# A change to a kernel

A Trainium2 kernel in Tile. Each change is traced through the code before it is run; then its result is given, and at the end why.

## The inputs

From the reference program:

~~~python
D_MODEL = 2048
BATCH = 1
SEQ = 256
DEPTH = 1
HEAD_DIM = 64
FOX_HEADS = D_MODEL // (2 * HEAD_DIM)
SWA_Q_HEADS = D_MODEL // (2 * HEAD_DIM)
SWA_KV_HEADS = SWA_Q_HEADS // 4
D_MIX = (FOX_HEADS + SWA_Q_HEADS) * HEAD_DIM
WINDOW = 128
SWA_BLOCK = WINDOW
Q_BLOCK = 128
D_FF = 5632
ROPE_THETA = 10000.0
EPS = 1e-6
SPLIT_SIZES = (
    FOX_HEADS * HEAD_DIM,
    FOX_HEADS * HEAD_DIM,
    FOX_HEADS * HEAD_DIM,
    FOX_HEADS,
    SWA_Q_HEADS * HEAD_DIM,
    SWA_KV_HEADS * HEAD_DIM,
    SWA_KV_HEADS * HEAD_DIM,
)
D_IN_PROJ = sum(SPLIT_SIZES)
SPLIT_POINTS = tuple(int(v) for v in np.cumsum(SPLIT_SIZES)[:-1])
kernel_name = "hybrid_fox_swa_sink_macaron"
_drawn_inputs = setup_inputs
def setup_inputs(seed: int = 0) -> dict:
    key = jax.random.key(seed)
    ks = jax.random.split(key, 24)
    f32 = jnp.float32
    def w(k, shape, fan_in):
        return jax.random.normal(k, shape, f32) * (fan_in ** -0.5)
    def gain(k, shape):
        return 1.0 + 0.02 * jax.random.normal(k, shape, f32)
    x = jax.random.normal(ks[0], (BATCH, SEQ, D_MODEL), f32)
    positions = jnp.broadcast_to(jnp.arange(SEQ, dtype=jnp.int32), (BATCH, SEQ))
    return {
        "x": x,
        "positions": positions,
        "norm_ffn1_g": gain(ks[1], (DEPTH, D_MODEL)),
        "ffn1_w_gate": w(ks[2], (DEPTH, D_MODEL, D_FF), D_MODEL),
        "ffn1_w_up": w(ks[3], (DEPTH, D_MODEL, D_FF), D_MODEL),
        "ffn1_w_down": w(ks[4], (DEPTH, D_FF, D_MODEL), D_FF),
        "norm_mix_g": gain(ks[5], (DEPTH, D_MODEL)),
        "w_in": w(ks[6], (DEPTH, D_MODEL, D_IN_PROJ), D_MODEL),
        "b_forget": 0.1 * jax.random.normal(ks[7], (DEPTH, FOX_HEADS), f32),
        "fox_q_norm_g": gain(ks[8], (DEPTH, HEAD_DIM)),
        "fox_k_norm_g": gain(ks[9], (DEPTH, HEAD_DIM)),
        "swa_q_norm_g": gain(ks[10], (DEPTH, HEAD_DIM)),
        "swa_k_norm_g": gain(ks[11], (DEPTH, HEAD_DIM)),
        "swa_sinks": 0.5 * jax.random.normal(ks[12], (DEPTH, SWA_Q_HEADS), f32),
        "out_norm_fox_g": gain(ks[13], (DEPTH, FOX_HEADS * HEAD_DIM)),
        "out_norm_swa_g": gain(ks[14], (DEPTH, SWA_Q_HEADS * HEAD_DIM)),
        "w_out": w(ks[15], (DEPTH, D_MIX, D_MODEL), D_MIX),
        "norm_ffn2_g": gain(ks[16], (DEPTH, D_MODEL)),
        "ffn2_w_gate": w(ks[17], (DEPTH, D_MODEL, D_FF), D_MODEL),
        "ffn2_w_up": w(ks[18], (DEPTH, D_MODEL, D_FF), D_MODEL),
        "ffn2_w_down": w(ks[19], (DEPTH, D_FF, D_MODEL), D_FF),
    }
def setup_inputs(seed=0):
    import zlib
    import numpy as np
    out = dict(_drawn_inputs(seed))
    spreads = {}
    factors = {'norm_ffn1_g': 5.153,
     'b_forget': 3.38,
     'fox_q_norm_g': 8.0,
     'fox_k_norm_g': 8.0,
     'swa_q_norm_g': 5.567,
     'swa_k_norm_g': 6.031,
     'swa_sinks': 41.767,
     'out_norm_fox_g': 112.254,
     'out_norm_swa_g': 117.55,
     'norm_ffn2_g': 29.043}
    for name, (base, spread) in spreads.items():
        noise = np.random.default_rng([zlib.crc32(name.encode()), seed]).standard_normal(out[name].shape)
        drawn = base * np.exp(spread * noise) if base else spread * noise
        out[name] = __import__('jax').numpy.asarray(drawn.astype(out[name].dtype))
    for name, factor in factors.items():
        out[name] = (out[name] * factor).astype(out[name].dtype)
    return out
~~~

## The kernel

This version passes the check below.

~~~python
from contextlib import ExitStack, nullcontext
import numpy as np
import concourse.bass as bass
import concourse.tile as tile
from concourse import mybir
from concourse._compat import with_exitstack
F32 = mybir.dt.float32
F32R = mybir.dt.float32r
I32 = mybir.dt.int32
BF16 = mybir.dt.bfloat16
AF = mybir.ActivationFunctionType
ALU = mybir.AluOpType
AX = mybir.AxisListType
P = 128
D = 2048
SEQ = 256
NT = SEQ // P
KD = D // P
FF = 5632
KF = FF // P
HD = 64
NH = 16
NKV = 4
EPS = 1e-6
WARM = 10
NSW = 16 + NH * HD + 2 * NKV * HD
SWC = NSW // 4
NEG = -3.0e38
REUSE = "tile"
MANUAL = {mybir.EngineType.DVE, mybir.EngineType.Activation, mybir.EngineType.SP}
NX = (2, 2, 2)
NB = FF // 512
UNITS = ["D" * 8, "DDSDSSDD"] + ["DSDSDSSD"] * (NB - 2)
FORMS = ((0, 1), (0, 2), (0, 3), (0, 4))
PLAN = [("U", 0)] + [x for b in range(1, NB) for x in (("U", b), ("D", (b - 1,)))][:-1] + [("D", (NB - 2, NB - 1))]
ADDER = "dve"
NSTAGE = 2
C_ID, C_ONE, C_TRI, C_MSK, C_INVF = 0, 128, 256, 384, 896
C_END = 928
V_G1, V_GM, V_G2, V_GF, V_GS = 0, 16, 32, 48, 56
V_BF, V_SINK, V_SQ, V_SK, V_FQ, V_FK = 64, 80, 96, 160, 224, 225
V_END = 226
TWO_PI = 2.0 * np.pi
INV_2PI = float(np.float32(1.0 / TWO_PI))
RND = 1.5 * 2.0**23
def _short(x, bits):
    m, e = np.frexp(x)
    return float(np.ldexp(np.round(np.ldexp(m, bits)), e - bits))
P1 = _short(TWO_PI, 12)
P2 = _short(TWO_PI - P1, 12)
P3 = float(np.float32(TWO_PI - P1 - P2))
def _residue(x):
    r = x - TWO_PI * np.round(x / TWO_PI)
    a = _short(r, 12)
    return a, float(np.float32(r - a))
Q1A, Q1B = _residue(2.0**9)
Q2A, Q2B = _residue(2.0**20)
@with_exitstack
def hybrid_layer(ctx: ExitStack, tc: tile.TileContext, a: dict, out: bass.AP):
    nc = tc.nc
    keep = ctx.enter_context(tc.tile_pool(name="keep", bufs=1))
    sp = ctx.enter_context(tc.tile_pool(name="sp", bufs=1))
    hold = ctx.enter_context(tc.tile_pool(name="hold", bufs=1))
    ring = ctx.enter_context(tc.tile_pool(name="ring", bufs=1))
    ps = ctx.enter_context(tc.tile_pool(name="ps", bufs=2, space=bass.MemoryType.PSUM))
    def keep_ring(name, dt):
        return [ring.tile([P, 2048], dt, name="%s%d" % (name, i)) for i in range(2)]
    def acc_pair():
        return [ps.tile([P, 512], F32, tag="acc", name="acc", bufs=6) for _ in range(NT)]
    def small_ps():
        return ps.tile([P, 512], F32, tag="sm", name="sm", bufs=2)
    def score_ps():
        return ps.tile([P, 512], F32, tag="acc", name="sc", bufs=6)
    SLOT = 2048
    rings = [keep_ring("raw", F32), keep_ring("whi", F32R), keep_ring("wlo", F32R)]
    extra = [[], [], []]
    turn = [0, 0, 0]
    def slot(i):
        slots = rings[i] + extra[i]
        turn[i] = (turn[i] + 1) % len(slots)
        return slots[turn[i]]
    half = [0]
    def weights(src):
        n = src.shape[1] // 2
        at = half[0] = (half[0] + 1) % 4
        raw, hi, lo = (r[at // 2][:, at % 2 * 1024 : at % 2 * 1024 + 1024] for r in rings)
        if n % 512:
            raw, hi, lo = (t.rearrange("p (k n) -> p k n", k=2)[:, :, :n] for t in (raw, hi, lo))
            src = src.rearrange("p (k n) -> p k n", k=2)
        nc.sync.dma_start(raw, src)
        parts(hi, lo, raw)
        return tuple(r[at // 2][:, at % 2 * 1024 : at % 2 * 1024 + 1024] for r in rings[1:])
    def parts(hi, lo, src):
        nc.scalar.copy(hi, src)
        nc.vector.tensor_tensor(out=lo, in0=src, in1=hi.bitcast(F32), op=ALU.subtract)
    def cols_of(t):
        return [t[:, i * 512 : i * 512 + 512] for i in range(t.shape[1] // 512)]
    def load(src, pieces=1):
        raw = slot(0)
        n = SLOT // pieces
        for i in range(pieces):
            nc.sync.dma_start(raw[:, i * n : i * n + n], src[:, i * n : i * n + n])
        return raw
    def prepare(kind, raw, pieces=1):
        hi, lo = slot(1), slot(2)
        if kind == "D":
            n = SLOT // pieces
            for i in range(pieces):
                m = slice(i * n, i * n + n)
                parts(hi[:, m], lo[:, m], raw[:, m])
            return list(zip(cols_of(hi), cols_of(lo)))
        sums, hs, ls = slot(0), slot(1), slot(2)
        tt = nc.vector.tensor_tensor
        nc.scalar.copy(hi[:, :1536], raw[:, :1536])
        tt(
            out=sums[:, :1024].rearrange("p (j n) -> p j n", j=2),
            in0=raw.rearrange("p (j n) -> p j n", j=4)[:, 0:3:2, :],
            in1=raw[:, 1536:2048].unsqueeze(1).broadcast_to([P, 2, 512]), op=ALU.add,
        )
        nc.scalar.copy(hs[:, :1024], sums[:, :1024])
        tt(out=sums[:, 1024:1536], in0=sums[:, 0:512], in1=raw[:, 1024:1536], op=ALU.add)
        tt(out=sums[:, 1536:2048], in0=sums[:, 1024:1536], in1=raw[:, 512:1024], op=ALU.add)
        nc.scalar.copy(hs[:, 1024:], sums[:, 1024:])
        tt(out=lo[:, :1536], in0=raw[:, :1536], in1=hi[:, :1536].bitcast(F32), op=ALU.subtract)
        tt(out=ls, in0=sums, in1=hs.bitcast(F32), op=ALU.subtract)
        return list(zip(cols_of(hi)[:3], cols_of(lo)[:3])) + list(zip(cols_of(hs), cols_of(ls)))
    def pipeline(steps):
        free, n = len(rings[1]) + len(extra[1]), 0
        turn[:] = [-1] * 3
        for step in [None] + steps:
            if step is not None:
                step["mm"](step["w"])
                free += step["need"]
                for f in step["after"]:
                    f()
            while n < len(steps) and steps[n]["need"] <= free:
                nxt = steps[n]
                nxt["w"] = nxt["prep"]()
                free -= nxt["need"]
                n += 1
            for f in step["late"] if step is not None else ():
                f()
    cst = keep.tile([P, C_END], F32, name="cst")
    vec = keep.tile([P, 256], F32, name="vec")
    pos = keep.tile([P, NT], I32, name="pos")
    hold.tile([P, 214], F32, name="pad")
    h = hold.tile([P, NT, D], F32, name="h")
    ident = cst[:, C_ID : C_ID + P]
    ones = cst[:, C_ONE : C_ONE + P]
    tri = cst[:, C_TRI : C_TRI + P]
    m_swa = cst[:, C_MSK : C_MSK + SEQ]
    m_fox = cst[:, C_MSK + SEQ : C_MSK + 2 * SEQ]
    m_caus = m_fox[:, P:SEQ]
    nc.scalar.dma_start(vec[:, :V_END], a["vec"])
    def half_u(i):
        return hold.tile([P, 8, 2, SEQ], F32R, tag="u%d" % i, name="u%d" % i, bufs=1)
    def new_u():
        halves = [half_u(0), half_u(1)]
        return lambda k: halves[k // 8][:, k % 8]
    def tiles_of(t):
        return lambda k: t[:, k]
    def mean_rsqrt(pool, ssq, n, width, tag):
        x = pool.tile([P, n], F32, tag=tag + "x", name=tag + "x")
        y = pool.tile([P, n], F32, tag=tag + "y", name=tag + "y")
        t = pool.tile([P, n], F32, tag=tag + "t", name=tag + "t")
        nc.vector.tensor_scalar(
            out=x, in0=ssq, scalar1=1.0 / width, scalar2=EPS, op0=ALU.mult, op1=ALU.add
        )
        nc.vector.tensor_scalar(
            out=t.bitcast(I32), in0=x.bitcast(I32), scalar1=1, scalar2=None,
            op0=ALU.logical_shift_right,
        )
        nc.vector.tensor_scalar(
            out=y.bitcast(I32), in0=t.bitcast(I32), scalar1=-1.0, scalar2=float(0x5F3759DF),
            op0=ALU.mult, op1=ALU.add,
        )
        for _ in range(3):
            nc.vector.tensor_tensor(out=t, in0=y, in1=y, op=ALU.mult)
            nc.vector.scalar_tensor_tensor(
                out=t, in0=t, scalar=-0.5, in1=x, op0=ALU.mult, op1=ALU.mult
            )
            nc.vector.scalar_tensor_tensor(
                out=y, in0=t, scalar=1.5, in1=y, op0=ALU.add, op1=ALU.mult
            )
        return y
    def split_scaled(dst, src, gain):
        nc.scalar.mul(dst[:, 0, :], src, gain)
        nc.vector.scalar_tensor_tensor(
            out=dst[:, 1, :], in0=src, scalar=gain, in1=dst[:, 0, :].bitcast(F32),
            op0=ALU.mult, op1=ALU.subtract,
        )
    def add_squares(ssq, src, first):
        if first:
            nc.scalar.activation(ssq, src, AF.Square)
            return
        sq = sp.tile([P, 2, SEQ], F32, tag="sqh", name="sqh", bufs=2)
        nc.scalar.activation(sq, src, AF.Square)
        nc.gpsimd.tensor_tensor(out=ssq, in0=ssq, in1=sq, op=ALU.add)
    def rstd_tokens(ssq, width, tag):
        pb = small_ps()
        for t in range(NT):
            for i in range(2):
                nc.tensor.matmul(
                    pb[:, t : t + 1], lhsT=ssq[:, i, t * P : (t + 1) * P], rhs=ones[:, 0:1],
                    start=(i == 0), stop=(i == 1),
                )
        return mean_rsqrt(sp, pb[:, :NT], NT, width, tag)
    def mm3(o, shi, slo, mhi, mlo, start, stop):
        nc.tensor.matmul(o, lhsT=shi, rhs=mhi, start=start, stop=False)
        nc.tensor.matmul(o, lhsT=shi, rhs=mlo, start=False, stop=False)
        nc.tensor.matmul(o, lhsT=slo, rhs=mhi, start=False, stop=stop)
    def token_major(acc, u, nk, src_w, width=512, then=()):
        for kg in range(nk // 2):
            with tc.high_priority():
                hi, lo = weights(src_w[kg])
            for k, t in [(k, t) for k in range(2) for t in range(NT)]:
                kk = kg * 2 + k
                m = slice(k * 512, k * 512 + width)
                ts_ = slice(t * P, (t + 1) * P)
                mm3(
                    acc[t][:, :width], u(kk)[:, 0, ts_], u(kk)[:, 1, ts_], hi[:, m], lo[:, m],
                    start=(kk == 0), stop=(kk == nk - 1),
                )
            if kg == 1:
                for f in then:
                    f()
    def into_rows(src, c, finish):
        for i in range(2):
            bt = small_ps()
            for j in range(2):
                for t in range(NT):
                    m = slice((2 * i + j) * P, (2 * i + j + 1) * P)
                    nc.tensor.transpose(bt[:, j * SEQ + t * P : j * SEQ + (t + 1) * P], src[:, t, m], ident)
            finish(4 * c + 2 * i, bt.rearrange("p (j t) -> p j t", j=2))
    def group(kind, p, st, form, R, Q, wts, first, last, edge):
        def stat(k, t):
            a = st(k)
            return a[:, 0, t * P : (t + 1) * P], a[:, 1, t * P : (t + 1) * P]
        k = 2 * p
        if kind == "D":
            order = [(i, t) for i in range(4) for t in range(NT)]
            if last:
                order.sort(key=lambda it: it[1])
            for i, t in order:
                j = i // 2
                kk = k + (0, 1, 1, 0)[i]
                mm3(
                    R[t][j], *stat(kk, t), *wts[i],
                    start=first and i % 2 == 0, stop=last and i % 2 == 1,
                )
            return
        fm = [(form[:, i, 0, :], form[:, i, 1, :]) for i in range(4)]
        for bank, sh, i, own in (
            (Q[0], stat(k, 0), 0, True), (R[0][0], stat(k + 1, 0), 1, False), (R[0][1], fm[0], 2, False),
            (Q[1], fm[3], 3, True), (Q[3], fm[2], 4, True), (Q[2], fm[1], 5, True),
            (R[1][0], stat(k + 1, 1), 6, False),
        ):
            mm3(bank, *sh, *wts[i], start=own and edge[0], stop=own and edge[1])
    def block(kinds, ids, st, forms, prep, after, R, Q):
        steps, count, ns = [], {"S": 0, "D": 0}, kinds.count("S")
        for n, kind in enumerate(kinds):
            p = ids[kind][count[kind]]
            count[kind] += 1
            def mm(wts, n=n, kind=kind, p=p, edge=(count["S"] == 1, count["S"] == ns)):
                if n == 0:
                    R.extend(acc_pair() for _ in range(NT))
                if kind == "S" and not Q:
                    Q.extend(acc_pair() + [small_ps(), small_ps()])
                group(kind, p, st, forms.get(p), R, Q, wts, n == 0, n == len(kinds) - 1, edge)
            then = list(after.get(n, ()))
            if kind == "S" and count["S"] == ns:
                then += after["sums"]
            if n == len(kinds) - 1:
                then += after["end"]
            steps.append({
                "late": after.get(("late", n), ()), "need": 2 if kind == "S" else 1, "mm": mm, "after": then,
                "prep": lambda kind=kind, p=p: prep(kind, p),
            })
        return steps
    def mix(r, x):
        a11, a12, a21, a22 = r[:, 0, :P], r[:, 1, :P], r[:, 0, P:], r[:, 1, P:]
        for o_, in0, in1 in (
            (x[:, 3], a21, a22), (x[:, 1], x[:, 3], a11), (x[:, 2], a11, a21),
        ):
            nc.vector.tensor_tensor(out=o_, in0=in0, in1=in1, op=ALU.subtract)
        nc.vector.tensor_tensor(out=x[:, 0], in0=x[:, 1], in1=a12, op=ALU.add)
    def mix_parts(x, ax):
        parts(ax[:, :, 0, :], ax[:, :, 1, :], x)
    def mix_tiles():
        return (
            sp.tile([P, 2, SEQ], F32, tag="sqh", name="r", bufs=2),
            sp.tile([P, 4, P], F32, tag="sqh", name="x", bufs=2),
        )
    def ffn(pool, u, rm, wgu, wd, first=None, done=None, out=None):
        fu = {p: pool.tile([P, 4, 2, P], F32R, name="fu%d" % p) for p in range(len(FORMS))}
        stt, tt = nc.vector.scalar_tensor_tensor, nc.vector.tensor_tensor
        steps, pend, rows, rms, held = [], [], {}, [rm], {}
        def flush():
            while pend:
                pend.pop(0)()
        def split_into(b):
            def f(k, v):
                if k == 0:
                    rows[b] = pool.tile([P, 4, 2, SEQ], F32R, tag="hT", name="hT", bufs=2)
                hs = rows[b][:, k : k + 2, :, :]
                nc.scalar.copy(hs[:, :, 0, :], v)
                tt(out=hs[:, :, 1, :], in0=v, in1=hs[:, :, 0, :].bitcast(F32), op=ALU.subtract)
            return f
        def sums_of(p):
            r, held[p] = mix_tiles()
            for j in range(2):
                v = u(2 * p + j)
                tt(out=r[:, j], in0=v[:, 0, :].bitcast(F32), in1=v[:, 1, :].bitcast(F32), op=ALU.add)
            mix(r, held[p])
        def unit(b):
            kinds = UNITS[b]
            ns = kinds.count("S")
            R, Q, got = [], [], {}
            def sums():
                s = got["s"] = pool.tile([P, NT, 512], F32, tag="s", name="s", bufs=1)
                x = sp.tile([P, 512], F32, tag="sqh", name="x", bufs=2)
                y = sp.tile([P, 512], F32, tag="sqh", name="y", bufs=2)
                got["up"] = (y, x)
                nc.scalar.copy(s[:, 0, :], Q[0])
                tt(out=x, in0=Q[2], in1=s[:, 0, :], op=ALU.add)
                tt(out=y, in0=Q[1], in1=x, op=ALU.subtract)
                tt(out=s[:, 1, :], in0=Q[3], in1=x, op=ALU.add)
                tt(out=x, in0=Q[1], in1=s[:, 1, :], op=ALU.subtract)
            def end():
                rm = rms[-1]
                if not got:
                    got["s"] = pool.tile([P, NT, 512], F32, tag="s", name="s", bufs=1)
                s = got["s"]
                up = got.get("up")
                for t in range(NT):
                    if up:
                        tt(out=s[:, t, :], in0=R[t][0], in1=s[:, t, :], op=ALU.add)
                    nc.scalar.activation(s[:, t, :], s[:, t, :] if up else R[t][0], AF.Silu, scale=rm[:, t : t + 1])
                    if up:
                        tt(out=up[t], in0=R[t][1], in1=up[t], op=ALU.add)
                for t in range(NT):
                    stt(
                        out=s[:, t, :], in0=up[t] if up else R[t][1], scalar=rm[:, t : t + 1], in1=s[:, t, :],
                        op0=ALU.mult, op1=ALU.mult,
                    )
                pend.append(lambda: into_rows(s, 0, split_into(b)))
            after = {1: [flush], "sums": [sums], "end": [end]}
            for p, (b_, n) in enumerate(FORMS):
                if b_ == b:
                    after.setdefault(n, []).append(lambda p=p: sums_of(p))
                    after.setdefault(("late", n), []).append(lambda p=p: mix_parts(held[p], fu[p]))
            prep = lambda kind, p: prepare(kind, load(wgu[b][p]))
            if b == 0 and first is not None:
                prep = first[0]
                for c in range(4):
                    after.setdefault(min(3 + c, 5), []).append(lambda c=c: first[1](c))
                after.setdefault(6, []).append(lambda: rms.append(first[2]()))
            return block(kinds, {"S": range(ns), "D": range(ns, 8)}, u, fu, prep, after, R, Q)
        def down(blocks, final):
            steps = []
            for cp in range(2):
                R = []
                def end(R=R, cp=cp):
                    c0 = 2 * cp * 512
                    for t in range(NT):
                        if ADDER == "dma" and not final:
                            st = pool.tile([P, 1024], F32, tag="st", name="st", bufs=NSTAGE)
                            for j in range(2):
                                nc.scalar.mul(st[:, j * 512 : j * 512 + 512], R[t][j], 0.5)
                            nc.gpsimd.dma_start(h[:, t, c0 : c0 + 1024], st, accum_op=ALU.add)
                            continue
                        for j in range(2):
                            last = out is not None and final and cp == 1 and (t, j) == (1, 1)
                            for a0, n in ((0, 256), (256, 256)) if last else ((0, 512),):
                                c = c0 + j * 512 + a0
                                o_ = h[:, t, c : c + n]
                                stt(out=o_, in0=R[t][j][:, a0 : a0 + n], scalar=0.5, in1=o_, op0=ALU.mult, op1=ALU.add)
                                if out is not None and final:
                                    q = nc.gpsimd if cp == 0 else nc.scalar if a0 else nc.sync
                                    q.dma_start(out[:, t, c : c + n], o_)
                    if final and done is not None:
                        pend.extend(f for j in range(2) for f in done(2 * cp + j))
                steps += block(
                    "D" * (2 * len(blocks)), {"D": range(2 * len(blocks))},
                    lambda k: rows[blocks[k // 4]][:, k % 4], {},
                    lambda kind, p, cp=cp: prepare(kind, load(wd[cp][2 * blocks[p // 2] + p % 2])),
                    {1: [flush], "end": [end]}, R, [],
                )
            return steps
        for n, (what, arg) in enumerate(PLAN):
            steps += unit(arg) if what == "U" else down(arg, n == len(PLAN) - 1)
        with tc.manual_schedule(engines=MANUAL) if MANUAL else nullcontext():
            pipeline(steps)
        return pend
    def residual(c, acc, scale):
        cs = slice(c * 512, (c + 1) * 512)
        for t in range(NT):
            sc = scale if isinstance(scale, float) else scale[:, t : t + 1]
            nc.vector.scalar_tensor_tensor(
                out=h[:, t, cs], in0=acc[t], scalar=sc, in1=h[:, t, cs], op0=ALU.mult, op1=ALU.add
            )
    def squares(ssq, c, pool=None):
        for t in range(NT):
            if pool is None:
                sq = sp.tile([P, 512], F32, tag="sqh", name="sqh", bufs=2)
            else:
                sq = pool.tile([P, NT, 512], F32, tag="s", name="sq", bufs=1)[:, 0]
            nc.scalar.activation(sq, h[:, t, c * 512 : (c + 1) * 512], AF.Square, accum_out=ssq[:, t, c : c + 1])
    def next_u(u, ssq, gcol, c):
        cs = slice(c * 512, (c + 1) * 512)
        squares(ssq, c)
        def finish(k, v):
            for j in range(2):
                split_scaled(u(k + j), v[:, j, :], vec[:, gcol + k + j : gcol + k + j + 1])
        return lambda: into_rows(h[:, :, cs], c, finish)
    def rstd_blocks(ssq, tag):
        tot = sp.tile([P, NT], F32, tag=tag + "s", name=tag + "s")
        nc.vector.tensor_reduce(out=tot, in_=ssq, axis=AX.X, op=ALU.add)
        return mean_rsqrt(sp, tot, NT, D, tag)
    u1 = new_u()
    with tc.tile_pool(name="f1", bufs=1) as fp:
        for i, (nm, dt) in enumerate((("rawx", F32), ("whix", F32R), ("wlox", F32R))):
            extra[i] = [fp.tile([P, 2048], dt, name=nm + str(j)) for j in range(NX[i])]
        xs = [fp.tile([P, 4, 2, SEQ], F32, tag="hT", name="xs%d" % i, bufs=2) for i in range(2)]
        zero = fp.tile([P, 512], BF16, tag="s", name="zero", bufs=1)
        nc.vector.memset(zero, 0.0)
        nc.scalar.mul(zero[:, 0:2], zero[:, 2:4], 1.0)
        warm = small_ps()
        for i in range(WARM):
            nc.tensor.matmul(warm, lhsT=zero[:, 0:P], rhs=zero, start=True, stop=True)
        def early(kind, p):
            xc = xs[p // 4][:, p % 4]
            nc.sync.dma_start(xc, a["xT"][p])
            for j in range(2):
                k = 2 * p + j
                split_scaled(u1(k), xc[:, j, :], vec[:, V_G1 + k : V_G1 + k + 1])
            w = prepare("D", load(a["wgu1"][0][p], (4, 2)[p] if p < 2 else 1), (4, 2)[p] if p < 2 else 1)
            if 3 <= p < 7:
                cs = slice((p - 3) * 512, (p - 2) * 512)
                nc.sync.dma_start(h[:, :, cs], a["x"].rearrange("t p d -> p t d")[:, :, cs])
            if p == 7:
                nc.sync.dma_start(cst, a["cst"])
                nc.sync.dma_start(pos, a["pos"])
            return w
        ss1 = sp.tile([P, NT, 4], F32, tag="ssb", name="ss1", bufs=2)
        um = new_u()
        ssm = sp.tile([P, NT, 4], F32, tag="ssb", name="ssm", bufs=2)
        then = ffn(
            fp, u1, None, a["wgu1"], a["wd1"], (early, lambda c: squares(ss1, c, fp), lambda: rstd_blocks(ss1, "rm")), lambda c: [next_u(um, ssm, V_GM, c)],
        )
    extra = [[], [], []]
    rm = rstd_blocks(ssm, "rm")
    with tc.tile_pool(name="mix", bufs=1) as mp:
        ap_ = mp
        n2 = NT * 32
        pf = ap_.tile([P, 32], F32, name="pf")[:, :NT]
        nc.vector.tensor_copy(pf, pos)
        ang = ap_.tile([P, NT, 32], F32, name="ang")
        invf = cst[:, C_INVF : C_INVF + 32]
        for t in range(NT):
            nc.vector.tensor_scalar_mul(ang[:, t, :], invf, pf[:, t : t + 1])
        ang = ang.rearrange("p t j -> p (t j)")
        part = ap_.tile([P, 3, n2], F32, tag="sq", name="part")
        cnt = ap_.tile([P, 2, n2], F32, tag="pr", name="cnt", bufs=2)
        tmp = ap_.tile([P, 3, n2], F32, tag="qp", name="tmp", bufs=2)
        def rounded(dst, src, magic, scale=1.0):
            nc.vector.tensor_scalar(out=dst, in0=src, scalar1=scale, scalar2=magic, op0=ALU.mult, op1=ALU.add)
            nc.vector.tensor_scalar(out=dst, in0=dst, scalar1=-magic, scalar2=None, op0=ALU.add)
        def reduced(x, k):
            rounded(k, x, RND, INV_2PI)
            for c in (P1, P2, P3):
                nc.vector.scalar_tensor_tensor(out=x, in0=k, scalar=-c, in1=x, op0=ALU.mult, op1=ALU.add)
        rounded(tmp[:, 0, :], ang, RND * 2.0**20)
        rounded(tmp[:, 1, :], ang, RND * 2.0**9)
        nc.vector.tensor_tensor(out=part[:, 0, :], in0=ang, in1=tmp[:, 1, :], op=ALU.subtract)
        nc.vector.tensor_tensor(out=tmp[:, 1, :], in0=tmp[:, 1, :], in1=tmp[:, 0, :], op=ALU.subtract)
        nc.vector.tensor_scalar_mul(cnt[:, 0, :], tmp[:, 1, :], 2.0**-9)
        nc.vector.tensor_scalar_mul(cnt[:, 1, :], tmp[:, 0, :], 2.0**-20)
        nc.vector.tensor_scalar_mul(part[:, 1, :], cnt[:, 0, :], Q1A)
        nc.vector.tensor_scalar_mul(part[:, 2, :], cnt[:, 1, :], Q2A)
        reduced(part, tmp)
        red = part[:, 0, :]
        for i in (1, 2):
            nc.vector.tensor_tensor(out=red, in0=red, in1=part[:, i, :], op=ALU.add)
        for i, q in ((0, Q1B), (1, Q2B)):
            nc.vector.scalar_tensor_tensor(
                out=red, in0=cnt[:, i, :], scalar=q, in1=red, op0=ALU.mult, op1=ALU.add
            )
        reduced(red, tmp[:, 0, :])
        pi_in = 3.1415925
        nc.vector.tensor_scalar(out=red, in0=red, scalar1=pi_in, scalar2=-pi_in, op0=ALU.min, op1=ALU.max)
        nc.vector.scalar_tensor_tensor(
            out=part[:, 1, :], in0=red, scalar=-1.0, in1=red, op0=ALU.mult, op1=ALU.max
        )
        nc.vector.tensor_scalar(
            out=part[:, 1, :], in0=part[:, 1, :], scalar1=-1.0, scalar2=float(np.pi / 2), op0=ALU.mult, op1=ALU.add
        )
        trig = ap_.tile([P, 2, NT, 32], F32, name="trig")
        nc.scalar.activation(trig.rearrange("p s t j -> p s (t j)"), part[:, 0:2, :], AF.Sin)
        sin_, cos_ = trig[:, 0], trig[:, 1]
        def rope_tables(name, gcol):
            g = vec[:, gcol : gcol + HD]
            ga = g[:, 0:32].unsqueeze(1).broadcast_to([P, NT, 32])
            gb = g[:, 32:64].unsqueeze(1).broadcast_to([P, NT, 32])
            tb = ap_.tile([P, 4, NT, 32], F32, name=name)
            for i, (x, y) in enumerate(((cos_, ga), (sin_, gb), (cos_, gb), (sin_, ga))):
                nc.vector.tensor_tensor(out=tb[:, i], in0=x, in1=y, op=ALU.mult)
            return tb
        tq = rope_tables("tq", V_SQ)
        tk = rope_tables("tk", V_SK)
        nsink = ap_.tile([P, 32], F32, name="nsink")[:, :NH]
        nc.vector.tensor_scalar_mul(nsink, vec[:, V_SINK : V_SINK + NH], -1.0)
        def softmax_pv(scores, mask, vals, dst, nsk=None, paired=False):
            s0 = ap_.tile([P, 4, P], F32, tag="s0", name="s0", bufs=2)
            s1_ = ap_.tile([P, 4, SEQ], F32, tag="s1", name="s1", bufs=2)
            if paired:
                bs = [score_ps() for _ in range(2)]
                for g in range(2):
                    for b in range(2):
                        scores(2 * b + g, 0, bs[b][:, g * P : (g + 1) * P])
                for b in range(2):
                    nc.vector.tensor_tensor(
                        out=s0[:, 2 * b : 2 * b + 2, :], in0=bs[b][:, : 2 * P].rearrange("p (j k) -> p j k", j=2),
                        in1=m_caus.unsqueeze(1).broadcast_to([P, 2, P]), op=ALU.add,
                    )
                bs = [score_ps() for _ in range(2)]
                for g in range(2):
                    for b in range(2):
                        scores(2 * b + g, 1, bs[b][:, g * SEQ : (g + 1) * SEQ])
            else:
                b0 = score_ps()
                for j in range(4):
                    scores(j, 0, b0[:, j * P : (j + 1) * P])
                nc.vector.tensor_tensor(
                    out=s0, in0=b0.rearrange("p (j k) -> p j k", j=4),
                    in1=m_caus.unsqueeze(1).broadcast_to([P, 4, P]), op=ALU.add,
                )
            for jj in range(2):
                if paired:
                    b1 = bs[jj]
                else:
                    b1 = score_ps()
                    for j in range(2):
                        scores(2 * jj + j, 1, b1[:, j * SEQ : (j + 1) * SEQ])
                nc.vector.tensor_tensor(
                    out=s1_[:, 2 * jj : 2 * jj + 2, :], in0=b1.rearrange("p (j k) -> p j k", j=2),
                    in1=mask.unsqueeze(1).broadcast_to([P, 2, SEQ]), op=ALU.add,
                )
            nm = ap_.tile([P, 2, 4], F32, tag="nm", name="nm", bufs=3)
            for i, s in ((0, s0), (1, s1_)):
                nc.vector.tensor_reduce(out=nm[:, i, :], in_=s, axis=AX.X, op=ALU.max, negate=True)
            den = ap_.tile([P, 2, 4], F32, tag="den", name="den", bufs=3)
            if nsk is not None:
                nb = nsk.unsqueeze(1).broadcast_to([P, 2, 2, 2])
                by4 = lambda x: x.rearrange("p i (b g) -> p i b g", b=2)
                nc.vector.tensor_tensor(out=by4(nm), in0=by4(nm), in1=nb, op=ALU.min)
            for i, s in ((0, s0), (1, s1_)):
                for j in range(4):
                    nc.scalar.activation(
                        s[:, j, :], s[:, j, :], AF.Exp, bias=nm[:, i, j : j + 1],
                        accum_out=den[:, i, j : j + 1],
                    )
            if nsk is not None:
                es = ap_.tile([P, 2, 4], F32, tag="es", name="es", bufs=3)
                nc.vector.tensor_tensor(out=by4(es), in0=by4(nm), in1=nb, op=ALU.subtract)
                nc.scalar.activation(es, es, AF.Exp)
                nc.vector.tensor_tensor(out=den, in0=den, in1=es, op=ALU.add)
            rd = ap_.tile([P, 2, 4], F32, tag="rd", name="rd", bufs=3)
            nc.vector.reciprocal(rd, den)
            for i, s in ((0, s0), (1, s1_)):
                for j in range(4):
                    nc.vector.tensor_scalar_mul(s[:, j, :], s[:, j, :], rd[:, i, j : j + 1])
            p0 = ap_.tile([P, 4, SEQ], F32, tag="p0", name="p0", bufs=1)
            p1 = ap_.tile([P, 4, P], F32, tag="p1", name="p1", bufs=1)
            for to, src in (
                (p0[:, :, 0:P], s0), (p0[:, :, P:SEQ], s1_[:, :, 0:P]), (p1, s1_[:, :, P:SEQ]),
            ):
                bt = small_ps()
                for j in range(4):
                    nc.tensor.transpose(bt[:, j * P : (j + 1) * P], src[:, j, :], ident)
                nc.scalar.copy(to, bt.rearrange("p (j k) -> p j k", j=4))
            bo = small_ps()
            for j in range(4):
                rows = slice(j % 2 * HD, j % 2 * HD + HD)
                c0 = j // 2 * SEQ
                nc.tensor.matmul(bo[rows, c0 : c0 + SEQ], lhsT=vals(0, j), rhs=p0[:, j, :], start=True, stop=False)
                nc.tensor.matmul(bo[rows, c0 + P : c0 + SEQ], lhsT=vals(1, j), rhs=p1[:, j, :], start=False, stop=True)
            nc.scalar.copy(dst, bo.rearrange("p (a t) -> p a t", a=2))
        prs = ap_.tile([P, NT, NSW], F32, tag="prs", name="prs")
        for c in range(4):
            acc = acc_pair()
            token_major(acc, um, KD, a["ws"][c], SWC, then=then)
            then = []
            for t in range(NT):
                nc.scalar.mul(prs[:, t, c * SWC : (c + 1) * SWC], acc[t][:, :SWC], rm[:, t : t + 1])
        def fox_mm(hf, i):
            acc = acc_pair()
            token_major(acc, um, KD, a["wf"][hf, i])
            return acc
        accq = fox_mm(0, 0)
        z = ap_.tile([P, NT, NH], F32, name="z")
        za = ap_.tile([P, NT, NH], F32, name="za")
        nc.vector.tensor_tensor(
            out=z, in0=prs[:, :, 0:NH], in1=vec[:, V_BF : V_BF + NH].unsqueeze(1).broadcast_to([P, NT, NH]), op=ALU.add
        )
        nc.vector.scalar_tensor_tensor(out=za, in0=z, scalar=-1.0, in1=z, op0=ALU.mult, op1=ALU.min)
        nc.scalar.activation(za, za, AF.Exp)
        nc.vector.tensor_scalar_add(za, za, 1.0)
        nc.scalar.activation(za, za, AF.Ln)
        nc.vector.scalar_tensor_tensor(out=z, in0=z, scalar=0.0, in1=za, op0=ALU.min, op1=ALU.subtract)
        cf = ap_.tile([P, NT, NH], F32, name="cf")
        pc = small_ps()
        nc.tensor.matmul(pc[:, 0:NH], lhsT=tri, rhs=z[:, 0, :], start=True, stop=True)
        nc.tensor.matmul(pc[:, NH : 2 * NH], lhsT=ones, rhs=z[:, 0, :], start=True, stop=False)
        nc.tensor.matmul(pc[:, NH : 2 * NH], lhsT=tri, rhs=z[:, 1, :], start=False, stop=True)
        nc.vector.tensor_copy(cf.rearrange("p t j -> p (t j)"), pc[:, 0 : 2 * NH])
        nqk = NH + NKV
        ssw = ap_.tile([P, NT, nqk], F32, name="ssw")
        for t in range(NT):
            for aa in range(2):
                n = nqk // 2
                sq = ap_.tile([P, n * HD], F32, tag="sq", name="sq")
                nc.scalar.activation(sq, prs[:, t, NH + aa * n * HD : NH + (aa + 1) * n * HD], AF.Square)
                nc.vector.tensor_reduce(
                    out=ssw[:, t, aa * n : (aa + 1) * n], in_=sq.rearrange("p (j e) -> p j e", e=HD),
                    axis=AX.X, op=ALU.add,
                )
        rw = mean_rsqrt(ap_, ssw.rearrange("p t j -> p (t j)"), NT * nqk, HD, "rw")
        rw = rw.rearrange("p (t j) -> p t j", t=NT)
        nc.vector.tensor_scalar_mul(rw[:, :, 0:NH], rw[:, :, 0:NH], HD**-0.5)
        ap_.tile([P, 96], F32, name="mpad")
        def unit_tile(shape, dt, name):
            return ap_.tile(shape, dt, tag="aT", name=name, bufs=3)
        qk = [unit_tile([P, 5, SEQ], F32, "qk%d" % aa) for aa in range(2)]
        for t in range(NT):
            qr = ap_.tile([P, nqk, HD], F32, tag="pr", name="qr", bufs=2)
            tr = ap_.tile([P, NH, 32], F32, tag="sq", name="tr")
            pq = prs[:, t, NH : NH + nqk * HD].rearrange("p (j e) -> p j e", e=HD)
            for j0, nj, tb in ((0, NH, tq), (NH, NKV, tk)):
                js = slice(j0, j0 + nj)
                x1, x2 = pq[:, js, 0:32], pq[:, js, 32:64]
                tab = [tb[:, i, t].unsqueeze(1).broadcast_to([P, nj, 32]) for i in range(4)]
                for es_, xa, ta, xb, tb_, op in (
                    (slice(0, 32), x1, tab[0], x2, tab[1], ALU.subtract),
                    (slice(32, 64), x2, tab[2], x1, tab[3], ALU.add),
                ):
                    o_ = qr[:, js, es_]
                    w_ = tr[:, 0:nj, :]
                    nc.vector.tensor_tensor(out=o_, in0=xa, in1=ta, op=ALU.mult)
                    nc.vector.tensor_tensor(out=w_, in0=xb, in1=tb_, op=ALU.mult)
                    nc.vector.tensor_tensor(out=o_, in0=o_, in1=w_, op=op)
            rb_ = rw[:, t, :].unsqueeze(2).broadcast_to([P, nqk, HD])
            ts_ = slice(t * P, (t + 1) * P)
            for aa in range(2):
                qp = ap_.tile([P, 5, P], F32, tag="qp", name="qp", bufs=2)
                for dst, j0, n in ((qp[:, 0:4, :], aa * 8, 8), (qp[:, 4:5, :], NH + 2 * aa, 2)):
                    nc.vector.tensor_tensor(
                        out=dst.rearrange("p g (b e) -> p b g e", b=2),
                        in0=qr[:, j0 : j0 + n, :].rearrange("p (b g) e -> p b g e", b=2),
                        in1=rb_[:, j0 : j0 + n, :].rearrange("p (b g) e -> p b g e", b=2), op=ALU.mult,
                    )
                bt, bk = small_ps(), small_ps()
                for g in range(5):
                    o_ = bt[:, g * P : (g + 1) * P] if g < 4 else bk[:, 0:P]
                    nc.tensor.transpose(o_, qp[:, g, :], ident)
                nc.scalar.copy(qk[aa][:, 0:4, ts_], bt.rearrange("p (g k) -> p g k", g=4))
                nc.vector.tensor_copy(qk[aa][:, 4, ts_], bk[:, 0:P])
        osw = ap_.tile([P, 8, SEQ], F32, name="osw")
        sss = ap_.tile([P, 2, SEQ], F32, name="sss")
        v0 = NH + nqk * HD
        def window_unit(n):
            aa, i = n // 2, n % 2
            def sc(j, blk, o_):
                rows = slice(j // 2 * HD, j // 2 * HD + HD)
                nk = SEQ if blk else P
                nc.tensor.matmul(
                    o_, lhsT=qk[aa][rows, 2 * i + j % 2, blk * P : (blk + 1) * P], rhs=qk[aa][rows, 4, 0:nk],
                    start=True, stop=True,
                )
            def val(kb, j):
                c0 = v0 + (2 * aa + j // 2) * HD
                return prs[:, kb, c0 : c0 + HD]
            dst = osw[:, 4 * aa + i : 4 * aa + i + 3 : 2, :]
            nsk = nsink.rearrange("p (k g) -> p k g", g=4)[:, 2 * aa : 2 * aa + 2, 2 * i : 2 * i + 2]
            softmax_pv(sc, m_swa, val, dst, nsk, paired=True)
            add_squares(sss, dst, n == 0)
        ofx = ap_.tile([P, 8, SEQ], F32, name="ofx")
        ssx = ap_.tile([P, 2, SEQ], F32, name="ssx")
        aug = {}
        def fox_evac(i, acc):
            pr = ap_.tile([P, NT, 512], F32, tag="pr", name="pr", bufs=2)
            ssf = ap_.tile([P, NT, 8], F32, tag="ssf", name="ssf", bufs=2)
            for t in range(NT):
                nc.scalar.mul(pr[:, t, :], acc[t], rm[:, t : t + 1])
                sq = ap_.tile([P, 512], F32, tag="sq", name="sq")
                nc.scalar.activation(sq, pr[:, t, :], AF.Square)
                nc.vector.tensor_reduce(
                    out=ssf[:, t, :], in_=sq.rearrange("p (j e) -> p j e", e=HD), axis=AX.X, op=ALU.add
                )
            rf = mean_rsqrt(ap_, ssf.rearrange("p t j -> p (t j)"), NT * 8, HD, "rf")
            if i == 0:
                nc.vector.tensor_scalar_mul(rf, rf, HD**-0.5)
            return pr, rf.rearrange("p (t j) -> p t j", t=NT)
        def fox_rows(hf, i, pr, rf):
            gcol = (V_FQ, V_FK)[i]
            if i == 0:
                aug[hf] = [unit_tile([HD + 2, 2, 4, SEQ], F32, "aug%d" % jj) for jj in range(2)]
            for t in range(NT):
                qa = ap_.tile([P, 8, HD + 2], F32, tag="qp", name="qa", bufs=2)
                nc.vector.tensor_tensor(
                    out=qa[:, :, 0:HD], in0=pr[:, t, :].rearrange("p (j e) -> p j e", e=HD),
                    in1=rf[:, t, :].unsqueeze(2).broadcast_to([P, 8, HD]), op=ALU.mult,
                )
                nc.gpsimd.memset(qa[:, :, HD + 1 - i : HD + 2 - i], -1.0 if i == 0 else 1.0)
                nc.vector.tensor_copy(
                    qa[:, :, HD + i : HD + i + 1].rearrange("p j o -> p (j o)"),
                    cf[:, t, hf * 8 : hf * 8 + 8],
                )
                for jj in range(2):
                    bt = small_ps()
                    for j in range(4):
                        nc.tensor.transpose(
                            bt[0 : HD + 2, j * P : (j + 1) * P], qa[:, jj * 4 + j, :], ident
                        )
                    scaled = nc.vector.tensor_scalar_mul if jj else nc.scalar.mul
                    scaled(
                        aug[hf][jj][:, i, :, t * P : (t + 1) * P],
                        bt[0 : HD + 2, :].rearrange("p (j k) -> p j k", j=4),
                        vec[0 : HD + 2, gcol : gcol + 1],
                    )
        def fox_v(hf, acc):
            for t in range(NT):
                nc.scalar.mul(vf[:, hf, t, :], acc[t], rm[:, t : t + 1])
        def fox_unit(hf, jj):
            k0 = hf * 4 + jj * 2
            qk_ = aug[hf][jj]
            def sc(j, blk, o_):
                nk = SEQ if blk else P
                nc.tensor.matmul(
                    o_, lhsT=qk_[:, 0, j, blk * P : (blk + 1) * P], rhs=qk_[:, 1, j, 0:nk], start=True, stop=True
                )
            softmax_pv(
                sc, m_fox,
                lambda kb, j: vf[:, hf, kb, (jj * 4 + j) * HD : (jj * 4 + j + 1) * HD],
                ofx[:, k0 : k0 + 2, :],
            )
            add_squares(ssx, ofx[:, k0 : k0 + 2, :], k0 == 0)
        q0 = fox_evac(0, accq)
        acck = fox_mm(0, 1)
        window_unit(0)
        window_unit(1)
        fox_rows(0, 0, *q0)
        fox_rows(0, 1, *fox_evac(1, acck))
        accv = fox_mm(0, 2)
        window_unit(2)
        window_unit(3)
        rs = rstd_tokens(sss, NH * HD, "rs")
        vf = ap_.tile([P, 2, NT, 512], F32, tag="prs", name="vf")
        fox_v(0, accv)
        def gained(dst, src, gcol):
            for k in range(8):
                split_scaled(dst(k), src[:, k, :], vec[:, gcol + k : gcol + k + 1])
        def project(half, c, oT, r, then=()):
            acc = acc_pair()
            token_major(acc, oT, 8, a["wo"][half, c], then=then)
            residual(c, acc, r)
        accq = fox_mm(1, 0)
        fox_unit(0, 0)
        q1 = fox_evac(0, accq)
        acck = fox_mm(1, 1)
        fox_unit(0, 1)
        fox_rows(1, 0, *q1)
        k1 = fox_evac(1, acck)
        accv = fox_mm(1, 2)
        oTs = tiles_of(half_u(0))
        gained(oTs, osw, V_GS)
        fox_rows(1, 1, *k1)
        fox_v(1, accv)
        project(1, 0, oTs, rs)
        fox_unit(1, 0)
        project(1, 1, oTs, rs)
        fox_unit(1, 1)
        project(1, 2, oTs, rs)
        quarters = [unit_tile([P, 4, 2, SEQ], F32R, "oTf%d" % i) for i in range(2)]
        def oTf(k):
            return quarters[k // 4][:, k % 4]
        gained(oTf, ofx, V_GF)
        rx = rstd_tokens(ssx, NH * HD, "rx")
        project(1, 3, oTs, rs)
        u2 = new_u()
        ss2 = sp.tile([P, NT, 4], F32, tag="ssb", name="ss2", bufs=2)
        then = []
        for c in range(D // 512):
            project(0, c, oTf, rx, then)
            then = [next_u(u2, ss2, V_G2, c)]
        for f in then:
            f()
    rm2 = rstd_blocks(ss2, "rm")
    with tc.tile_pool(name="f2", bufs=1, reuse_waits=REUSE) as fp:
        for i, (nm, dt) in enumerate((("rawy", F32), ("whiy", F32R), ("wloy", F32R))):
            extra[i] = [fp.tile([P, 2048], dt, name=nm + str(j)) for j in range(NX[i])]
        ffn(fp, u2, rm2, a["wgu2"], a["wd2"], out=out.rearrange("(t p) d -> p t d", p=P))
def _arrays(x, positions, norm_ffn1_g, ffn1_w_gate, ffn1_w_up, ffn1_w_down, norm_mix_g, w_in, b_forget,
            fox_q_norm_g, fox_k_norm_g, swa_q_norm_g, swa_k_norm_g, swa_sinks, out_norm_fox_g, out_norm_swa_g,
            w_out, norm_ffn2_g, ffn2_w_gate, ffn2_w_up, ffn2_w_down):
    f32 = np.float32
    d = {}
    def blocks(w, rows, cols):
        n, m = w.shape
        w = w.reshape(n // P // rows, rows, P, m // cols, cols).transpose(3, 0, 2, 1, 4)
        return w.reshape(m // cols, n // P // rows, P, rows * cols)
    def cols(w):
        return blocks(w, 2, 512)
    def twos(w0, w1):
        x = np.stack([cols(w0).reshape(-1, w0.shape[0] // (2 * P), P, 2, 512), cols(w1).reshape(-1, w1.shape[0] // (2 * P), P, 2, 512)])
        x = np.stack([x[0, ..., 0, :], x[0, ..., 1, :], x[1, ..., 1, :], x[1, ..., 0, :]], -2)
        return x.reshape(*x.shape[:-2], 2048)
    def by_two(w):
        v = w.reshape(w.shape[0], -1, 2, 512)
        return twos(v[:, :, 0].reshape(w.shape[0], -1), v[:, :, 1].reshape(w.shape[0], -1))
    d["wgu1"], d["wd1"] = twos(ffn1_w_gate[0], ffn1_w_up[0]), by_two(ffn1_w_down[0])
    d["wgu2"], d["wd2"] = twos(ffn2_w_gate[0], ffn2_w_up[0]), by_two(ffn2_w_down[0])
    w = w_in[0]
    nf = NH * HD
    d["ws"] = blocks(w[:, 3 * nf :], 2, SWC)
    d["wf"] = np.stack([blocks(w[:, i * nf : (i + 1) * nf], 2, 512) for i in range(3)], 1)
    d["wo"] = np.stack([cols(w_out[0][:nf]), cols(w_out[0][nf:])])
    d["xT"] = x[0].T.reshape(KD // 2, 2, P, SEQ).transpose(0, 2, 1, 3)
    d["x"] = x[0].reshape(NT, P, D)
    d["pos"] = positions[0].reshape(NT, P).T
    vec = np.zeros((P, V_END), f32)
    for col, g in (
        (V_G1, norm_ffn1_g), (V_GM, norm_mix_g), (V_G2, norm_ffn2_g), (V_GF, out_norm_fox_g), (V_GS, out_norm_swa_g),
    ):
        n = g.shape[1] // P
        vec[:, col : col + n] = g[0].reshape(n, P).T
    vec[:, V_BF : V_BF + NH] = b_forget[0]
    vec[:, V_SINK : V_SINK + NH] = swa_sinks[0]
    vec[:, V_SQ : V_SQ + HD] = swa_q_norm_g[0]
    vec[:, V_SK : V_SK + HD] = swa_k_norm_g[0]
    vec[:HD, V_FQ] = fox_q_norm_g[0]
    vec[:HD, V_FK] = fox_k_norm_g[0]
    vec[HD : HD + 2, V_FQ : V_FK + 1] = 1.0
    d["vec"] = vec
    cst = np.zeros((P, C_END), f32)
    i, j = np.arange(P)[:, None], np.arange(P)[None, :]
    cst[:, C_ID : C_ID + P] = i == j
    cst[:, C_ONE : C_ONE + P] = 1.0
    cst[:, C_TRI : C_TRI + P] = i <= j
    cst[:, C_MSK : C_MSK + P] = np.where(j > i, 0.0, NEG)
    for m in (C_MSK + P, C_MSK + 3 * P):
        cst[:, m : m + P] = np.where(j <= i, 0.0, NEG)
    cst[:, C_INVF : C_INVF + 32] = (10000.0 ** (-np.arange(0, HD, 2, dtype=np.float64) / HD)).astype(f32)
    d["cst"] = cst
    return {k: np.ascontiguousarray(v) for k, v in d.items()}
def kernel(**inputs):
    import concourse.bacc as bacc
    from concourse.bass_utils import run_bass_kernel_spmd
    arrays = _arrays(**{k: np.asarray(v) for k, v in inputs.items()})
    nc = bacc.Bacc("TRN2", target_bir_lowering=False, num_devices=1)
    aps = {
        k: nc.dram_tensor("in_" + k, v.shape, mybir.dt.from_np(v.dtype), kind="ExternalInput").ap()
        for k, v in arrays.items()
    }
    out = nc.dram_tensor("out_0", (SEQ, D), F32, kind="ExternalOutput").ap()
    with tile.TileContext(nc, schedule_with_timeline_sim=True) as tc:
        hybrid_layer(tc, aps, out)
    r = run_bass_kernel_spmd(nc, [{"in_" + k: v for k, v in arrays.items()}], core_ids=[0])
    return r.results[0]["out_0"].reshape(1, SEQ, D)
~~~

## The check

Each version is built for the chip and then run in the instruction-level simulator with its race detector on. The run must end, and the outputs must be finite and agree with the reference within bounds. A version can fail by a data race, a semaphore race, a deadlock, NaN or inf, wrong values, a read of memory that it has not written, or a refusal by the build. The simulator fills memory that was never written with NaN and refuses most reads of bytes that still belong to an earlier tile. Tile gives a tile its slot at its first write; tiles of one tag take their slots in the order in which the code first writes them, while other ready work may be reordered; a deadlock over slots is found when the kernel is built. The race detector takes semaphore waits and drains, with what follows from them, as order. Queue order serves between TensorE's matmuls and transposes, except in the row-tile case below; on another engine it does not order a compute instruction's write after an earlier compute instruction's read, whatever the distance. It also counts as data races, when nothing orders them, two engines on one PSUM bank and 32-partition quadrant, reads included; two matmuls from different row tiles of one tiling mode into one bank and quadrant; and two Pool instructions in which different Q7 cores both read or both write the same 16 partitions, the cores being counted from each operand's start partition. A wait on an engine's compute instruction covers its earlier compute instructions. Most reads of SBUF or PSUM bytes last written under another tensor's name are refused, padding included.

## Change 1, to the kernel above

~~~diff
--- before.py
+++ after.py
@@ -30,11 +30,11 @@
 MANUAL = {mybir.EngineType.DVE, mybir.EngineType.Activation, mybir.EngineType.SP}
 NX = (2, 2, 2)
 NB = FF // 512
-UNITS = ["D" * 8, "DDSDSSDD"] + ["DSDSDSSD"] * (NB - 2)
-FORMS = ((0, 1), (0, 2), (0, 3), (0, 4))
+UNITS = ["D" * 8, "DDSSDSDD"] + ["SDSSDSDS"] * (NB - 2)
+FORMS = ((0, 1), (0, 2), (0, 3), (0, 4), (0, 5))
 PLAN = [("U", 0)] + [x for b in range(1, NB) for x in (("U", b), ("D", (b - 1,)))][:-1] + [("D", (NB - 2, NB - 1))]
-ADDER = "dve"
-NSTAGE = 2
+ADDER = "dma"
+NSTAGE = 3
 C_ID, C_ONE, C_TRI, C_MSK, C_INVF = 0, 128, 256, 384, 896
 C_END = 928
 V_G1, V_GM, V_G2, V_GF, V_GS = 0, 16, 32, 48, 56
~~~

### Trace

1. The diff, in order.
 - `UNITS`: unit 1 becomes "DDSSDSDD"; units 2 to 10 become "SDSSDSDS". This touches the flags and order of matmuls in PSUM tags `acc` and `sm`.
 - `FORMS` gains (0, 5): a fifth `fu` tile, `[P, 4, 2, P]` F32R, and one more `sums_of`/`mix_parts` in unit 0.
 - `ADDER = "dma"`: non-final `down` blocks go through `st` and an accumulating GpSimd DMA into `h`.
 - `NSTAGE = 3`: three `st` slots.

2. Are the counts consistent? "DDSSDSDD" has 3 S and 5 D: ids S 0..2, D 3..7. "SDSSDSDS" has 5 S and 3 D: S 0..4, D 5..7. Each p of 0..7 occurs once. `forms.get(p)` for S reaches p=4, and `fu` now has keys 0..4.

3. Is `fu[4]` written before use? In unit 0, step 5 runs `sums_of(4)`, which reads u(8) and u(9). In ffn1 these come from `early` with p=4, prepared before step 4's matmuls; in ffn2 from `next_u`. `mix_parts` follows in "late" of step 5. The first reader is unit 2's step with p=4. Between the two, `squares(ss1, c, fp)` takes tag "s", not `sqh`, so the r and x slots are not contested.

4. Does SBUF still fit? Bytes per partition:
 - keep 3712 + 1024 + 32 = 4768; ring 6 × 8192 = 49152.
 - hold 864 + 16384 + 32768 = 50016; sp about 4096 + 384 = 4480.
 - f1: extra 49152, hT 16384, s 4096, fu 5 × 4096 = 20480, st 3 × 4096 = 12288, so 102400.
 The sum is 210816 against about 208 KiB, leaving about 2,000 bytes. f2 has the same members. It fits, narrowly.

5. Is the accumulating DMA legal and ordered? `nc.gpsimd.dma_start(h[...], st, accum_op=ALU.add)` is on the only queue that may accumulate, by the Trainium skill's page on DMA bandwidth and descriptors. Source and destination are F32, so no cast occurs. Each (t, c0) names its bytes once. Repeated adds to one range over D0, D1 and so on are tile accesses that Tile orders by semaphore. `st` goes round three slots with four uses per `down`; the fourth waits for the first DMA, which waits on nothing later. The `scalar.mul` reads PSUM and writes SBUF, which is legal.

6. Can an S at step 0 deadlock tag `sm`? Step 0 now takes both `sm` slots for `Q[2]` and `Q[3]` until `sums` after step 7, while `flush` after step 1 would need `small_ps` for `into_rows`. ACT order is manual, so a nonempty `pend` would block later preparation. But PLAN is U0, U1, D0, U2, D1, ...: U1's entry is flushed in D0 at its step 1, and a non-final `down` appends nothing. At U2 and later `pend` is empty. U0's entry is flushed in U1 after step 1, before its first S at step 2. No cycle.

7. Which matmul opens `R` in a unit that starts with S? For D, `start=first and i % 2 == 0`. For S, `mm3(bank, *sh, *wts[i], start=own and edge[0], stop=own and edge[1])`; the entries for `R[0][0]`, `R[0][1]` and `R[1][0]` have own False. So in U2, step 0 writes these three with start=False. Step 1 is D, but `n == 0` is False, so `R[1][1]` also opens with start=False. Steps 2 to 7 never set start on any R bank. U1 is sound: its n=0 is D.

8. What do those banks hold? With six `acc` slots used in turn: U0 0-3, U1 4,5,0,1 and Q 2,3, D0 4,5,0,1 then 2,3,4,5, U2's R 0,1,2,3. These were filled over all 512 columns by D0's matmuls, bits set. The Trainium skill's PSUM page says a matmul without the first flag adds where the bit is set, and that ScalarE or VectorE access does not alter the bits. So gate and up of U2 are the true sums plus D0's down partial sums. The same holds through U10, in both ffns. The contents are finite.

9. The last step being S leaves `R` without stop; the skill gives the last flag no effect. `Q` is opened at S number 1 and closed at number 5, and `sums` precedes `end` in `then`, so `got` is filled.

10. Weighing: the missing start in units 2 to 10 is certain on every schedule. Stale sums of ordinary size enter Silu and the product, far beyond tolerance. The accumulation is governed by written-bits and the old data is finite, so wrong values are the likeliest report; a refusal of the accumulation as a read of an earlier tile's bytes is the alternative. Space, form tiles and the DMA adder appear to hold. Forecast: wrong values.

Verdict before the run: it gives wrong values (chance of passing: 4 in 100).

### Result

The version read memory that it had not written, or went out of bounds.

~~~text
RuntimeError: Attempt to read data for psum tensor acc_909 (id: 26) accessed memory that's potentially conflicting with
  - acc_765 (line 69, id: 19)
~~~

## Trying a fix

Step 7 found it: units 2 to 10 open `R` with start=False. The refused read of `acc_909` over bytes of `acc_765` is likely that addition onto an earlier tile's bank. Each `R` bank needs start at its first matmul; mending `group` keeps the new `UNITS`.

~~~diff
--- before.py
+++ after.py
@@ -245,7 +245,8 @@
                 j = i // 2
                 kk = k + (0, 1, 1, 0)[i]
+                opens, closes = edge if t and j else (first, last)
                 mm3(
                     R[t][j], *stat(kk, t), *wts[i],
-                    start=first and i % 2 == 0, stop=last and i % 2 == 1,
+                    start=opens and i % 2 == 0, stop=closes and i % 2 == 1,
                 )
             return
@@ -256,5 +257,6 @@
             (R[1][0], stat(k + 1, 1), 6, False),
         ):
-            mm3(bank, *sh, *wts[i], start=own and edge[0], stop=own and edge[1])
+            opens, closes = edge if own else (first, last)
+            mm3(bank, *sh, *wts[i], start=opens, stop=closes)
     def block(kinds, ids, st, forms, prep, after, R, Q):
         steps, count, ns = [], {"S": 0, "D": 0}, kinds.count("S")
@@ -262,5 +264,5 @@
             p = ids[kind][count[kind]]
             count[kind] += 1
-            def mm(wts, n=n, kind=kind, p=p, edge=(count["S"] == 1, count["S"] == ns)):
+            def mm(wts, n=n, kind=kind, p=p, edge=(count[kind] == 1, count[kind] == kinds.count(kind))):
                 if n == 0:
                     R.extend(acc_pair() for _ in range(NT))
~~~

An S at step 0 now opens the three shared banks, and the first D opens `R[1][1]`, which no S touches; the closing flags follow the same rule. Only flags change, so tiles, space and instruction counts stay those of a version that was built. What remains is whatever the first stop hid: the accumulating DMA into `h` and the rounding of five S steps. Each traces as sound, so a pass is likely. Chance of passing: 86 in 100.

The patched version passed the check.

The run confirms that opening each R bank at its first matmul cures the fault on the check, though the patched version was not run on a chip. All of the change is kept: both `UNITS` entries, the fifth form, the DMA adder and the three `st` slots. No order is added and no overlap given up. The closing flags changed in the same run, so it does not prove them needed.

## Why change 1 failed

The deciding rule is on the PSUM page of the Trainium skill, together with the check's refusal of bytes last written under another tensor's name: a matmul without the first flag adds where the written bit is set, and such an add reads what the bank's earlier owner left. In the passing kernel "DSDSDSSD" and "DDSDSSDD" begin with D, which protected the same S lines. By that page a chip would add the stale sums without an error, so its values would be wrong (not run).

The trace in hindsight. Steps 7 and 8 reached the cause. Step 10 went wrong: "wrong values are the likeliest report; a refusal of the accumulation as a read of an earlier tile's bytes is the alternative". It assumed that finite old data lets the simulator run to the comparison. Step 8 had itself found the bits set and the banks held by D0's tiles, and an add onto set bits is a read of another tensor's bytes. The refusal therefore comes at the first such matmul, before any output is compared.

Step 8's slot numbers assume strict rotation, which the message does not confirm; any earlier `acc` owner with set bits suffices. The space sum in step 4, 210816 bytes, recounts correctly. The DMA adder, three `st` slots and fifth form are untouched by the repair, and the patched version passed with them.

To carry over. When the order of step kinds in a PSUM accumulation group changes, find the first matmul into each bank and check that it has `start=True`. If it has not, if nothing has zeroed the bank for the new tile, and if the slot's earlier tile left written bits set, expect this checker to report a read of that tile's bytes before any wrong value.
